# Transformer layer with biased attention heads, top-k selection, gated output and MLP

A Trainium2 kernel in Tile, and a series of changes to it. Each change is traced through the code, then its result is given.

Class `Weights`, with its instance `W`, loads weight units in order, up to `AHEAD = 4` units before their use, and splits each into F32R parts `hi` and `lo`, so that a product in `prod` becomes three matmuls accumulated in PSUM. The attention heads add Toeplitz bias tiles to their logits, and the output projection, layer norm and gate follow in `store`, `X`, `PL`, `Y` and `x1`. In the MLP the up loop writes squared-ReLU activations into the `hT` slices. The down projection treats the pairs in `SEQ` with seven products per pair, for which `form(i)` builds weight differences in three steps; `weights` advances these generators as it splits the units listed in `steps`. Tile derives the waits that the data needs from the accesses to each tile, and tiles of one tag take over a slot when the earlier tile is released.

## The inputs

The reference program's inputs, by name, type and shape:

~~~text
x: float32 [1, 256, 1024]
p: float32 [1, 1, 256, 256]
w_in: float32 [1, 1024, 3528]
w_gate: float32 [1, 1024, 3072]
w_br_a: float32 [1, 384, 1024]
w_br_b: float32 [1, 256, 1024]
w_br_c: float32 [1, 384, 1024]
w_out: float32 [1, 1024, 1024]
ln1_g: float32 [1, 1024]
ln1_b: float32 [1, 1024]
w_up: float32 [1, 1024, 4096]
w_down: float32 [1, 4096, 1024]
w_ple_gate: float32 [1, 1024, 1024]
w_ple: float32 [1, 256, 1024]
ln2_g: float32 [1, 1024]
ln2_b: float32 [1, 1024]
rel_bias: float32 [32, 24]
~~~

## The kernel

This version passes the check below. Parts that the changes do not touch are left out, as marked.

~~~python
import math
from contextlib import ExitStack
import numpy as np
import concourse.bass as bass
import concourse.tile as tile
from concourse import mybir
from concourse._compat import with_exitstack
F32 = mybir.dt.float32
F32R = mybir.dt.float32r
ALU = mybir.AluOpType
AF = mybir.ActivationFunctionType
AX = mybir.AxisListType
PSUM = bass.MemoryType.PSUM
DRAM = bass.MemoryType.DRAM
D = 1024
S = 256
KT = D // 128
DH = 64
N_BUCKETS = 32
MAX_DISTANCE = 2048
N_BIAS = 24
TOPK = 64
ALPHA = 2.0 ** 0.25
EPS = 1e-5
NEG = -1e30
GONE = -3e38
N_U = 384
AQ, AK, AV, IQ, IK, IW, BQ, BK, BV, CQ, CK, CV = (
    0, 384, 448, 512, 1024, 1088, 1096, 1864, 2120, 2376, 2760, 3144)
AHEAD = 4
FIRST = 4
DV = 640
EARLY = 6
TASKS = ("4 va 5 g 6 7 g 8 g g 9 g 10 11 g 12 g g vb g 13 14 g g 15 16 g g 17 18 g g "
         "19 g c 20 g c g c 21 g c g c g c g g g c c a a a a o o o o").split()
class Apart:
    def __init__(self, t, at):
        self.t, self.at = t, at
    def __getitem__(self, key):
        o = self.at[key[1].start // 128]
        return self.t[:, o:o + 128]
    def runs(self, a, b):
        i, end = a // 128, b // 128
        while i < end:
            j = i + 1
            while j < end and self.at[j] - self.at[j - 1] == self.at[i + 1] - self.at[i]:
                j += 1
            yield 128 * i, 128 * j
            i = j
    def view(self, a, b):
        i, n = a // 128, (b - a) // 128
        step = self.at[i + 1] - self.at[i] if n > 1 else 128
        t = self.t[:, self.at[i]:self.at[i] + n * step]
        return t.rearrange("p (k c) -> p k c", c=step)[:, :, 0:128]
def blocks(t, a, b):
    return (t.view(a, b) if isinstance(t, Apart) else
            t[:, a:b].rearrange("p (k c) -> p k c", c=128))
class Weights:
    def __init__(self, tc, raw, part):
        self.tc, self.nc = tc, tc.nc
        self.raw, self.part = raw, part
        self.units, self.done, self.parts, self.after = [], 0, {}, ()
        self.subs, self.copies, self.loads = [], [], []
    def add(self, src, n, hi=None, lo=None, stage=None, by="v", urgent=0, at=(0, 0)):
        i = len(self.units)
        self.units.append((src, n, hi, lo, stage, by, urgent, at))
        return i
    def _split(self, u):
        nc = self.nc
        src, n, hi, lo, r, by, _, at = self.units[u]
        if callable(src):
            r = src()
        elif r is None:
            r = self.raw.tile([128, 1024], F32, name="raw", tag="raw")[:, :n]
        if not callable(src):
            self.loads.append(nc.sync.dma_start(r, src).ins)
        if hi is None:
            hi = self.part.tile([128, 1088], F32R, name="whi", tag="whi")
            lo = self.part.tile([128, 1216], F32R, name="wlo", tag="wlo")
# ... lines 80 to 83 left out
        if not isinstance(hi, Apart):
            i = nc.scalar.copy(hi, r)
        self.copies.append(i.ins)
        if by == "d":
            nc.scalar.mul(lo, r, -1.0)
            self.subs.append(nc.gpsimd.dma_start(lo, r, accum_op=ALU.add).ins)
            self.parts[u] = (hi, lo)
            return
        c = n if by == "v" else by * n // 1024
        for e, c0, c1 in ((nc.vector, 0, c), (nc.gpsimd, c, n)):
            if not isinstance(lo, Apart):
# ... lines 95 to 99 left out
            for x in lo.runs(c0, c1):
                i = e.tensor_tensor(blocks(lo, *x), blocks(r, *x), blocks(hi, *x).bitcast(F32),
                                    op=ALU.subtract)
        self.subs.append(i.ins)
        self.parts[u] = (hi, lo)
    def get(self, i, ahead=AHEAD):
        while self.done <= min(i + ahead, len(self.units) - 1):
            with ExitStack() as held:
                held.enter_context(self.tc.high_priority(offset=self.units[self.done][6]))
                ins = self.after
                if self.units[self.done][2] is not None:
                    ins = (*ins, self.copies[-1], self.subs[-1])
                for x in ins:
                    held.enter_context(self.tc.issue_after(x))
                self._split(self.done)
            self.done += 1
        return self.parts.pop(i)
@with_exitstack
def hybrid_layer(ctx: ExitStack, tc: tile.TileContext, x0, xn, pT, wqk, wva, wvb, wg, wbc, wba,
                 wout, wup, wdn, wpg, wple, lnrow, rel, gone, out):
    nc = tc.nc
    pe, act, dve, pool = nc.tensor, nc.scalar, nc.vector, nc.gpsimd
    keep = ctx.enter_context(tc.tile_pool(name="keep", bufs=1))
    raw = ctx.enter_context(tc.tile_pool(name="raw", bufs=5))
    part = ctx.enter_context(tc.tile_pool(name="part", bufs=5))
    queries = ctx.enter_context(ExitStack())
    qpool = queries.enter_context(tc.tile_pool(name="q", bufs=8))
    dram = ctx.enter_context(tc.tile_pool(name="dr", bufs=1, space=DRAM))
    mm = ctx.enter_context(tc.tile_pool(name="mm", bufs=3, space=PSUM))
    banks = ctx.enter_context(tc.tile_pool(name="banks", bufs=1, space=PSUM))
    W = Weights(tc, raw, part)
    def turns(ids):
        while True:
            for i in ids:
                yield banks.tile([128, 512], F32, name=f"b{i}", tag=f"b{i}")
    ps_s, ps_t, ps_v, ps_a = turns((0, 1, 2)), turns((3,)), turns((4,)), turns((0, 1, 3, 2, 4))
    ident = keep.tile([128, 128], F32, name="ident")
# ... lines 137 to 139 left out
    half = keep.tile([128, 1], F32, name="half")
    warm = keep.tile([128, 1], F32, name="warm")
    ph = keep.tile([128, 2, S], F32R, name="ph")
    pl = keep.tile([128, 2, S], F32R, name="pl")
# ... lines 144 to 146 left out
    t = banks.tile([128, 512], F32, name="b4", tag="b4")
# ... lines 148 to 150 left out
    def prod(ps, a, b, first, last, hold=False, more=False, low=2):
        terms = [(0, 0), (0, 1)]
        terms.insert(low, (1, 0))
        for n, (x, y) in enumerate(terms):
            i = pe.matmul(ps, lhsT=a[x], rhs=b[y], start=first and n == 0, stop=last and n == 2,
                          skip_group_check=more)
            if hold and n == 0:
                pin(i)
        return i
    def wide(t, cs):
        h, o = cs.start // 512 * 512, cs.start % 512 // 2
        t = t[:, h:h + 512].rearrange("p (a c) -> p c a", a=2)
        return t[:, o:o + (cs.stop - cs.start) // 2]
    def pairs(ps):
        return ps.rearrange("p (c a) -> p c a", a=2)
    def inturn(t):
        return t.rearrange("p (a c) -> p c a", a=2)
    def order(ps):
        return ps.rearrange("p (c a) -> p a c", a=2)
    def halves(t):
        return t.rearrange("p (a c) -> p a c", a=2)
    def gemm(ps, units, xs, k=0, ahead=AHEAD):
        for u in units:
            hi, lo = W.get(u, ahead)
            for o in range(0, hi.shape[1], 128):
                prod(pairs(ps), (hi[:, o:o + 128], lo[:, o:o + 128]), xs[k], k == 0, k == len(xs) - 1,
                     low=TURN["g"][k])
                k += 1
    mid = ctx.enter_context(ExitStack())
    pm = mid.enter_context(tc.tile_pool(name="pm", bufs=1))
    one = ctx.enter_context(ExitStack())
    right = lambda n, b: one.enter_context(tc.tile_pool(name=n, bufs=b, side="right"))
    p1, k1, kp = (right(n, b) for n, b in (("p1", 1), ("k1", 2), ("kp", 3)))
    xh = p1.tile([128, KT, S], F32R, name="xh")
    xl = p1.tile([128, KT, S], F32R, name="xl")
    xs = [(inturn(xh[:, k]), inturn(xl[:, k])) for k in range(KT)]
    n_u = [0]
    G = pm.tile([128, 24, S], F32, name="G")
    early = G.rearrange("p i s -> p (i s)").rearrange("p (u c) -> p u c", c=1024)
    def add(*a, at=(0, 0), by=DV):
        i = n_u[0]
        n_u[0] += 1
        stage = early[:, i - 5] if 5 <= i < 5 + EARLY else None
        return W.add(*a, by=by if i < 58 or by == "d" else "v", at=at, stage=stage)
    LOW = {"g": (8, 168, 328, 488, 648, 776, 904, 1032), "c": (40, 200, 360, 520, 648),
           "a": (40, 200, 360, 520, 680, 840)}
    TURN = {"g": (0, 2, 1, 2, 2, 0, 1, 2), "c": (2, 0, 2, 1, 2), "a": (2, 1, 2, 2, 2, 0)}
    u_q = [[] for _ in range(FIRST)]
    u_g, u_bc, u_ba, u_out = [], [], [], []
    for t in TASKS:
        if t == "va":
            u_va = [add(wva[i], 656) for i in range(4)]
        elif t == "vb":
            u_vb = [add(wvb[i], 768, at=(56, 56)) for i in range(4)]
        elif t in "gcao":
            u, w, n = {"g": (u_g, wg, 1024), "c": (u_bc, wbc, 640), "a": (u_ba, wba, 768),
                       "o": (u_out, wout, 1024)}[t]
            u.append([add(w[len(u)], n, at=(40, LOW[t]) if t in LOW else (0, 0),
                          by=615 if t == "c" else DV)])
        else:
            u_q.append([add(wqk[int(t) - FIRST], 1024, at=(40, LOW["g"]))])
    def toeplitz(h0, step):
        t = tp.tile([128, 3, 256], F32, name="T", tag="T")
        for i in range(3):
            nc.sync.dma_start(t[:, i], bass.AP(
                tensor=tabd.tensor, offset=tabd.offset + (h0 + i * step) * N_U + 1,
                ap=[[1, 128], [1, 256]]))
        return t
    def natural(t, i, a, b):
        return t[:, i, 256 - b:256 - a][:, ::-1]
    pts = [p1.tile([128, 3, 2, 128], F32R, name=f"pt{i}") for i in range(2)]
    idx = p1.tile([128, 384], F32, name="idx")
    am = p1.tile([128, 384], F32, name="am")
    V = p1.tile([128, 2, 11, 128], F32R, name="V")
    iw = p1.tile([128, 2, 8], F32, name="iw")
    relt = pm.tile([128, 56], F32, name="gap")[0:N_BIAS, 0:N_BUCKETS]
# ... lines 227 to 230 left out
    b = _buckets()
    ends = np.nonzero(np.diff(b, append=-1))[0] + 1
    with tc.issue_after(pool.tensor_copy(far[:, 0:16], relt[:, 0:16]).ins):
        pool.dma_start(tab, gone)
    for k, (n0, n1) in enumerate(zip(ends[15:-1], ends[16:])):
        pool.tensor_copy(far[:, n0:n1], relt[:, 16 + k:17 + k].to_broadcast([N_BIAS, n1 - n0]))
    pool.tensor_tensor(tab[:, 128:384], tab[:, 128:384], far, op=ALU.subtract)
    tabd = dram.tile([N_BIAS, N_U], F32, name="tabd")
# ... lines 239 to 244 left out
    QC = (slice(0, 128), slice(128, 384))
    def mmbank(shape):
        t = mm.tile([128, 512], F32, name="mm", tag="mm")
        return t[:, 0:256] if shape == 256 else t
    last = [None, None]
    banks_first = [False]
    def freed(*ins):
        if banks_first[0]:
            W.after = tuple(i.ins for i in ins)
        return ins[0].ins
    def q_pair(ps, scale=-0.125):
        q = qpool.tile([128, 2, S], F32R, name="q", tag="q")
        hi, lo, ps = halves(q[:, 0]), halves(q[:, 1]), order(ps)
        i = (act.mul(hi, ps, scale),
             dve.scalar_tensor_tensor(lo, ps, scale, hi.bitcast(F32), op0=ALU.mult,
                                      op1=ALU.subtract))
        freed(*i)
        last[:] = (x.ins for x in i)
        return q
    def k_pair(a, b=None):
        k = (kp if b is None else k1).tile([128, 2, S], F32R, name="k", tag="k")
        for d, ps in ((slice(0, 128), a),) if b is None else ((slice(0, 64), a),
                                                             (slice(64, 128), b)):
            hi, lo, ps = halves(k[d, 0]), halves(k[d, 1]), order(ps)
            freed(act.copy(hi, ps), dve.tensor_tensor(lo, ps, hi.bitcast(F32), op=ALU.subtract))
        return k
    n_g, n_c = [0], [0]
    def fill(what):
        for w in what:
# ... lines 274 to 280 left out
            n_c[0] += 1
            hi, lo = W.get(u_bc[f][0])
            ps = mmbank(512).rearrange("p (i s) -> p i s", i=2)
            for i, (k0, k1) in enumerate(((3, 5), (5, 8))):
                for k in range(k0, k1):
                    c = slice((k - 3) * 128, (k - 2) * 128)
# ... lines 287 to 294 left out
    def feat(f, ahead=AHEAD):
        ps = mmbank(256)
        gemm(ps, u_q[f], xs, ahead=ahead)
        if f > 8:
            next(side, None)
        return ps
    def logits(k, *qs, hs=(1, 0)):
        ss = [next(ps_s if n < 3 else ps_t)[:, 0:384] for n in range(2 * len(qs))]
        with tc.high_priority(offset=500):
            for n, q in enumerate(qs):
                for b in ((0, 1), (1, 0))[n]:
                    c = slice(b * 128, (b + 1) * 128)
                    for i, (x, y) in enumerate(((1, 0), (0, 0), (0, 1))):
                        for h in hs:
                            d = slice(64 * h, 64 * h + 64)
# ... lines 310 to 314 left out
    op = pm.tile([128, 8, 2, S], F32R, name="op")
    def values(units, n, h0, heads, withiw):
        pss = [mmbank(512) for _ in range(2)]
        done = []
        for i in range(4):
            hi, lo = W.get(units[i], AHEAD - (i == 3))
            for j in range(2):
                k = 2 * i + j
                c = slice(j * n, (j + 1) * n)
                for b in range(2):
                    t = slice(b * 128, (b + 1) * 128)
                    done.append(prod(pairs(pss[b][:, :n]), (xh[:, k, t], xl[:, k, t]),
                                     (inturn(hi[:, c]), inturn(lo[:, c])),
                                     k == 0, k == KT - 1).ins)
        v_out(pss, n, h0, heads, withiw)
        return done
    def v_out(pss, n, h0, heads, withiw):
        for b in range(2):
            src = pss[b][:, :heads * DH].rearrange("p (h d) -> p h d", d=DH)
            if withiw:
                act.copy(iw[:, b], pss[b][:, heads * DH:n])
            freed(act.copy(V[:, b, h0:h0 + heads, 0:DH], src),
                  dve.tensor_tensor(V[:, b, h0:h0 + heads, DH:128], src,
                                    V[:, b, h0:h0 + heads, 0:DH].bitcast(F32), op=ALU.subtract))
    n_pt = [0]
    def attend(P, vh, o, h):
        pt = pts[n_pt[0] % 2]
        n_pt[0] += 1
        t = next(ps_t)[:, 0:384]
        for i in range(3):
            pe.transpose(t[:, 128 * i:128 * i + 128], P[:, 128 * i:128 * i + 128], ident)
# ... lines 346 to 348 left out
        dve.tensor_tensor(lo, x, hi.bitcast(F32), op=ALU.subtract)
        v = next(ps_v)
        for i, (b0, b1) in enumerate(((0, 2), (2, 3))):
            pe.matmul(v[:, 256 * i:].rearrange("p (m c q) -> p m c q", c=64, q=2), lhsT=V[:, i, vh],
                      rhs=pt[:, b0:b1].rearrange("p b a (q c) -> p (b a) c q", q=2),
                      start=i == 0, stop=i == 1)
        v = v.rearrange("p (b a t) -> p b a t", b=2, a=2)
        x = wk2.tile([64, 2, 2, 128], F32, name="ov", tag="ov")
# ... lines 357 to 360 left out
    def pair_out(o, kt):
        act.copy(op[:, kt, 0], o)
        dve.tensor_tensor(op[:, kt, 1], o, op[:, kt, 0].bitcast(F32), op=ALU.subtract)
    def scale_rows(P, den):
        r = sm.tile([128, 2], F32, name="r", tag="r")
        dve.reciprocal(r, den)
        for b in range(2):
            act.mul(P[:, QC[b]], P[:, QC[b]], r[:, b:b + 1])
    def head(s, t0, t1, vh, o, h):
        e = wk.tile([128, 384], F32, name="e", tag="e")
        mx = sm.tile([128, 2], F32, name="mx", tag="mx")
        den = sm.tile([128, 2], F32, name="den", tag="den")
        for b, t in enumerate((t0, t1)):
            dve.tensor_tensor_reduce(e[:, QC[b]], s[h][:, QC[b]], t, op0=ALU.add, op1=ALU.min,
                                     scale=1.0, scalar=-GONE, accum_out=mx[:, b:b + 1])
        for b in range(2):
            act.activation(e[:, QC[b]], e[:, QC[b]], AF.Exp, bias=mx[:, b:b + 1], scale=-1.0,
                           accum_out=den[:, b:b + 1])
        scale_rows(e, den)
        attend(e, vh, o, h)
    def slots(qs, k, Ts, vh, o, adds, two):
        es = [wk2.tile([128, 3, 384], F32, name="eb", tag="eb") for _ in range(2)]
        mxs = [sm.tile([128, 2, 3], F32, name="mxb", tag="mxb") for _ in range(2)]
        for g in range(3):
# ... lines 385 to 389 left out
            for h in range(2):
                for b, t in enumerate((natural(Ts[h], g, 128, 256), natural(Ts[h], g, 0, 256))):
                    dve.tensor_tensor_reduce(es[h][:, g, QC[b]], s[h][:, QC[b]], t, op0=ALU.add,
                                             op1=ALU.min, scale=1.0, scalar=-GONE,
                                             accum_out=mxs[h][:, b, g:g + 1])
        for h in range(2):
            e = es[h]
            m = sm.tile([128, 2], F32, name="mx", tag="mx")
            den = sm.tile([128, 2], F32, name="den", tag="den")
# ... lines 399 to 406 left out
    with ExitStack() as begin:
        st = begin.enter_context(tc.tile_pool(name="st", bufs=1, side="right"))
        sh = st.tile([128, KT, FIRST * 128], F32R, name="sh")
        st.tile([128, 32], F32, name="gap")
        sl = st.tile([128, KT, FIRST * 128], F32R, name="sl")
        st.tile([128, 16], F32, name="pad")
        g0 = G.rearrange("p i s -> p (i s)").rearrange("p (k c) -> p k c", k=KT)
        cut = [((0, 384), (384, 768)) if k == 0 else ((0, 768),) for k in range(KT)]
        with tc.high_priority(offset=1000):
            for k in range(KT):
                for i, (a, b) in enumerate(cut[k]):
                    e = nc.scalar if i else nc.sync
                    e.dma_start(g0[:, k, a:b], x0[k, :, a:b])
            for k in range(KT):
# ... lines 421 to 425 left out
                dve.tensor_tensor(sl[:, k], g0[:, k, S:], sh[:, k].bitcast(F32), op=ALU.subtract)
        first = [next(ps_s if f < 3 else ps_t)[:, 0:S] for f in range(FIRST)]
        for k in range(KT):
            for i, (w, x) in enumerate(((sh, xh), (sh, xl), (sl, xh))):
                for f in range(FIRST):
                    pe.matmul(pairs(first[f]), lhsT=w[:, k, 128 * f:128 * f + 128],
# ... lines 432 to 438 left out
    def visit(j, s):
        r = wk2.tile([128, 768], F32, name="ri", tag="eb")
        r = r.rearrange("p (h k) -> p h k", h=2)
        for h in range(2):
            with tc.issue_after(W.copies[10]) if j == 3 else ExitStack():
                act.activation(r[:, h], s[h], AF.Relu)
            n = 2 * j + h
            dve.scalar_tensor_tensor(idx[:, QC[1]], r[:, h, QC[1]], iw[:, 1, n:n + 1],
                                     idx[:, QC[1]], op0=ALU.mult, op1=ALU.add)
            act.mul(r[:, h, QC[0]], r[:, h, QC[0]], iw[:, 0, n:n + 1])
            pool.tensor_tensor(idx[:, QC[0]], idx[:, QC[0]], r[:, h, QC[0]], op=ALU.add)
        yield
# ... lines 451 to 460 left out
    def topk():
        for r in range(TOPK // 8):
            with tc.issue_after(last[1]):
                for b in range(2):
                    m8 = sm.tile([128, 8], F32, name="m8", tag="m8")
                    dve.max(m8, idx[:, QC[b]])
                    dve.match_replace(idx[:, QC[b]], in_to_replace=m8, in_values=idx[:, QC[b]],
                                      imm_value=GONE)
            yield
        dve.tensor_scalar(am, idx, -2e38, -NEG, op0=ALU.is_gt, op1=ALU.mult)
    side = topk()
    def opair():
        return wk2.tile([128, S], F32, name="o", tag="o")
    for j in range(2):
# ... lines 475 to 481 left out
        for g in range(3):
            qs.append(q_pair(feat(6 + 4 * j + g)))
            if g:
                fill("g")
# ... lines 486 to 492 left out
    pr = tp.tile([128, 3, 256], F32, name="T", tag="T")[:, 0:2]
# ... lines 494 to 498 left out
    for j in range(3):
# ... lines 500 to 504 left out
        for h in range(2):
            n = 2 * j + h
            if n % 3 == 0:
                T = toeplitz(18 + n, 1)
            head(s, natural(T, n % 3, 128, 256), natural(T, n % 3, 0, 256), 5 + n, o, h)
            fill("g")
        pair_out(o, 5 + j)
    for _ in side:
        pass
    T = None
    q = q_pair(feat(19))
    for j in range(3):
        s = logits(kA, q)
        o = opair()
        for h in range(2):
            n = 2 * j + h
            if n % 3 == 0:
                T = toeplitz(n, 1)
            ta = wk.tile([128, 384], F32, name="ta", tag="ta")
            with tc.issue_after(W.subs[-3]):
                pool.tensor_tensor(ta[:, 0:128], natural(T, n % 3, 128, 256), am[:, 0:128],
                                   op=ALU.add)
                pool.tensor_tensor(ta[:, 128:384], natural(T, n % 3, 0, 256), am[:, 128:384],
                                   op=ALU.add)
            head(s, ta[:, 0:128], ta[:, 128:384], 0, o, h)
            if h and j < 2:
                q = q_pair(feat(20 + j))
            fill("gc")
        pair_out(o, j)
    fill("gggcc")
    W.after = ()
    one.close()
    p2 = ctx.enter_context(tc.tile_pool(name="p2", bufs=1, side="right", reuse_waits="tile"))
    store = p2.tile([128, 14080], F32R, name="store")
    rows1 = p2.tile([128, 2, D], F32, name="rows1", tag="rows1")
    p2.tile([128, 256], F32, name="gap")
    X = p2.tile([128, 2, D], F32, name="X", tag="X")
    PL = p2.tile([128, 2, D], F32, name="PL", tag="PL")
    p2.tile([128, 72], F32, name="pad")
    def row_load(t, i, e=act):
        e.dma_start(t, lnrow[i:i + 2].rearrange("r d -> (r d)").partition_broadcast(128)
                    .rearrange("p (r d) -> p r d", r=2))
    with tc.issue_after(W.loads[-1]):
        row_load(rows1, 0, nc.sync)
    wo = store[:, 0:8192].rearrange("p (k a c) -> p k a c", k=4, a=2)
    u_out = [u[0] for u in u_out]
    u_out += [add(wout[4 + i], 1024, wo[:, i, 0], wo[:, i, 1]) for i in range(4)]
    u_ple = [add(wple[i], 1024) for i in range(2)]
    u_pg = [add(wpg[i], 1024) for i in range(8)]
    UP = 64, 80
    u_up = [[add(wup[i], 1024, at=UP)] for i in range(32)]
    H = (slice(0, 512), slice(512, 1024))
    class Wide:
        def __init__(self, units, stat, cut=(H, H)):
            self.units, self.stat, self.cut, self.ws = units, stat, cut, {}
            self.acc = [[next(ps_a) for _ in H] for _ in range(2)]
        def get(self, k, ahead=AHEAD):
            if k not in self.ws:
                self.ws[k] = W.get(self.units[k], ahead)
        def go(self, acc, k, b, cs, first, last, hold=False, more=False):
            hi, lo = self.ws[k]
            prod(pairs(acc), self.stat(k, b), (wide(hi, cs), wide(lo, cs)), k == first, k == last,
                 hold, more)
        def step(self, k, ahead=AHEAD, bs=(0, 1), last=None, whole=None):
            self.get(k, ahead)
            for b in bs:
                for c, cs in enumerate(H):
                    end = (whole or len(self.units)) if cs in self.cut[b] else last
                    self.go(self.acc[b][c], k, b, cs, 0, end - 1)
        def finish(self, ks, done, spare):
            for k in ks:
                self.ws[k] = W.get(self.units[k], min(AHEAD, ks[-1] - k + spare))
            for b in range(2):
                for c, cs in enumerate(self.cut[b]):
                    whole = cs in H
                    acc = self.acc[b][c] if whole else mmbank(256)
                    for k in ks:
                        self.go(acc, k, b, cs, 0 if whole else ks[0], ks[-1])
                    done(b, c, acc)
    T2 = (slice(0, 128), slice(128, 256))
    mt, made = [], []
    def merge(p):
        hi, lo = W.get(u_ba[p][0])
        ps = mmbank(512).rearrange("p (f s) -> p f s", f=2)
        for f in range(2):
# ... lines 590 to 600 left out
        for f in range(2):
            o = 8192 + 512 * (2 * p + f)
            m = store[:, o:o + 512].rearrange("p (a s) -> p a s", a=2)
            i = (act.mul(m[:, 0], g[:, f], 0.5),
                 dve.scalar_tensor_tensor(m[:, 1], g[:, f], 0.5, m[:, 0].bitcast(F32),
                                          op0=ALU.mult, op1=ALU.subtract))
            mt.append(m)
            made.append([x.ins for x in i])
    outp = Wide(u_out, lambda k, b: (mt[k][:, 0, T2[b]], mt[k][:, 1, T2[b]]))
    for p in range(4):
        merge(p)
# ... lines 612 to 617 left out
    p3 = ctx.enter_context(tc.tile_pool(name="p3", bufs=1, reuse_waits="tile"))
    w2 = ctx.enter_context(tc.tile_pool(name="w2", bufs=2, reuse_waits="tile"))
    s2 = ctx.enter_context(tc.tile_pool(name="s2", bufs=4, reuse_waits="tile"))
    more = p3.tile([128, 4096], F32R, name="more")
    Y = p3.tile([128, 2, D], F32, name="Y")
    x1 = p3.tile([128, 2, KT, 2, 128], F32R, name="x1", tag="x1")
# ... lines 624 to 626 left out
    def stats(y, b, c, n):
        if c == 0:
            st[b] = s2.tile([128, 3, 6], F32, name="st", tag="st")
        pin(dve.bn_stats(st[b][:, c], y))
        if c < n - 1:
            return None
        mv = s2.tile([128, 2], F32, name="mv", tag="mv")
        rs = s2.tile([128, 1], F32, name="rs", tag="rs")
        pin(dve.bn_aggr(mv, st[b][:, 0:n]))
        pin(dve.tensor_scalar(rs, mv[:, 1:2], EPS, None, op0=ALU.add))
        pool.tensor_tensor(rs, rs, half, op=ALU.pow)
        return mv, rs
    def norm1(dst, y, mr, rows, cs):
        return dve.scalar_tensor_tensor(dst, y, mr[0][:, 0:1], rows[:, 0, cs], op0=ALU.subtract,
                                        op1=ALU.mult)
    def norm2(dst, mr, rows, cs, src=None):
        return dve.scalar_tensor_tensor(dst, dst if src is None else src, mr[1], rows[:, 1, cs], op0=ALU.mult,
                                        op1=ALU.add)
    mr, pt = {}, {}
    def n1(b, c):
        pin(norm1(Y[:, b, H[c]], Y[:, b, H[c]], mr[b], rows1, H[c]))
    def n2(b, c):
        return pin(norm2(Y[:, b, H[c]], mr[b], rows1, H[c]))
    def ln1(b, c, acc):
        y = Y[:, b, H[c]]
        pin(dve.scalar_tensor_tensor(y, X[:, b, H[c]], ALPHA, acc, op0=ALU.mult, op1=ALU.add))
        if (b, c) == (1, 0):
            n2(0, 0)
        mr[b] = stats(y, b, c, 2)
        if (b, c) == (0, 1):
            n1(0, 0)
    def turn(b, c, ps):
        pt[b, c] = ps = ps.rearrange("p (k t) -> p k t", t=128)
        for k in range(4):
            pin(pe.transpose(ps[:, k], Y[:, b, (4 * c + k) * 128:(4 * c + k + 1) * 128], ident))
        return act.copy(x1[:, b, 4 * c:4 * c + 4, 0], ps)
    def low(b, c):
        k = slice(4 * c, 4 * c + 4)
        return pin(dve.tensor_tensor(x1[:, b, k, 1], pt[b, c], x1[:, b, k, 0].bitcast(F32),
                                     op=ALU.subtract))
    outp.finish((4, 5, 6, 7), ln1, 5)
    wp = [W.get(u, 0) for u in u_ple]
    for i in range(4):
        if i == 3:
            turn(0, 0, next(ps_a))
            low(0, 0)
        b, cs = i // 2, H[i % 2]
# ... lines 674 to 679 left out
    def ple(b, c, acc):
        sg = w2.tile([128, D], F32, name="sg", tag="a8")[:, 0:512]
        act.activation(sg, acc, AF.Tanh, scale=0.5)
        p = PL[:, b, H[c]]
        dve.scalar_tensor_tensor(p, sg, 1.0, p, op0=ALU.add, op1=ALU.mult)
        dve.scalar_tensor_tensor(acc, Y[:, b, H[c]], ALPHA, p, op0=ALU.mult, op1=ALU.add)
    pg = Wide(u_pg, lambda k, b: (x1[:, b, k, 0], x1[:, b, k, 1]))
    def gate(k, b, c):
        pg.get(k, 0)
        pg.go(pg.acc[b][c], k, b, H[c], 0, 7, True)
    def split(k, *after):
        W.after = after
        pg.get(k, 0)
    n1(1, 0)
    n2(1, 0)
    n1(0, 1)
    gate(0, 0, 0)
    gate(0, 0, 1)
    gate(1, 0, 0)
    i0 = turn(1, 0, mmbank(512))
    i1 = low(1, 0)
    gate(1, 0, 1)
    split(2, i1.ins)
    def some(k, b, c, terms):
        for x, y in terms:
            pin(pe.matmul(pairs(pg.acc[b][c]), lhsT=pg.stat(k, b)[x], rhs=wide(pg.ws[k][y], H[c]),
                          start=False, stop=False))
    for c in range(2):
        some(2, 0, c, ((0, 0), (1, 0)))
    for k in range(2):
        for c in range(2):
            gate(k, 1, c)
    n2(0, 1)
    n1(1, 1)
    i1 = n2(1, 1)
    split(3, i1.ins)
    split(4, i1.ins)
    for c in range(2):
        some(2, 0, c, ((0, 1),))
    for c in range(2):
        gate(2, 1, c)
    i0 = [turn(b, 1, mmbank(512)) for b in range(2)]
    i1 = [low(b, 1) for b in range(2)]
    W.after = i0[1].ins, i1[1].ins
    pg.get(5)
    W.after = ()
    for k in range(3, 8):
        pg.step(k)
    for b in range(2):
        for c in range(2):
            ple(b, c, pg.acc[b][c])
    SEQ = ((0, 1), 2, (3, 4), 5, (6, 7), 8, (9, 10), 11, (12, 13), 14, (15, 16), 17, (18, 19), 20,
           (21, 22), 23, 24, 25)
    LATE = range(26, 32)
    PAIRS = [k for k in SEQ if isinstance(k, tuple)]
    hT, at, room = {}, 0, 0
    for k in (*SEQ, *LATE):
        i = PAIRS.index(k) if k in PAIRS else -1
        n = 512 if i < 0 else 1792
        if i in (0, 1):
            t = p2.tile([128, 2048], F32R, name=("X", "PL")[i], tag=("X", "PL")[i])[:, 0:n]
        elif i == 4:
            t = p2.tile([128, 2048], F32R, name="rows1", tag="rows1")[:, 0:n]
        elif i in (2, 3) or k == 2:
            t = more[:, room:room + n]
            room += n
        else:
            t = store[:, at:at + n]
            at += n
        hT[k] = t.rearrange("p (a c) -> p a c", a=2)
    assert at <= 14080 and room <= 4096
    wr, wt = {}, {}
    def load(i):
        wr[i] = r = xr[:, i % 2] if i else p3.tile([128, 2, D], F32, name="rows", tag="rows")
        k1, k2 = PAIRS[i]
        nc.sync.dma_start(r[:, 0], wdn[k1])
        for h in range(2):
            nc.sync.dma_start(r[:, 1, H[h]], wdn[k2, :, H[1 - h]])
    def form(i):
        t = p3.tile([128, 2, D], F32, name="rows", tag="rows") if i % 2 else Y
        wt[i] = t = t.rearrange("p b d -> p (b d)")
        r = wr[i].rearrange("p b d -> p (b d)")
        yield dve.tensor_tensor(t[:, 0:1024], r[:, 512:1536], r[:, 0:1024], op=ALU.subtract)
        yield dve.tensor_tensor(r[:, 512:1024], r[:, 1024:1536], t[:, 0:512], op=ALU.subtract)
        yield dve.tensor_tensor(t[:, 1024:1536], r[:, 1536:2048], r[:, 512:1024],
                                op=ALU.subtract)
    def last_part(i):
        if 0 < i < len(PAIRS) - 2:
            later.append(i + 2)
        return wt[i][:, 1024:1536]
    later = []
    u_dn, steps = {}, {}
    for k in (*SEQ, *LATE):
        if k in PAIRS:
            i = PAIRS.index(k)
            u_dn[k] = [add(f, n, by=by) for f, n, by in (
                (lambda i=i: wr[i][:, 1], 1024, "d" if i else DV), (lambda i=i: wt[i][:, 0:1024], 1024, DV),
                (lambda i=i: wr[i][:, 0], 1024, DV), (lambda i=i: last_part(i), 512, DV))]
        elif k < 30:
            u_dn[k] = [add(wdn[k], 1024)]
    for i in range(1, len(PAIRS)):
        behind = u_dn[PAIRS[i - 1]][1:] if i > 1 else u_dn[2] * 2 + u_dn[PAIRS[1]][0:1]
        for u in behind:
            steps.setdefault(u, []).append(i)
    going = {}
    def relu2(dst, ps):
        dve.tensor_reduce(dst, ps.rearrange("p a t b -> p b t a"), axis=AX.X, op=ALU.add)
        act.activation(dst, dst, AF.Relu)
        act.activation(dst, dst, AF.Square)
    half_of = {k: p for p in PAIRS for k in p}
    a8 = spare = None
    for f in range(32):
        if f == 16:
            with tc.issue_after(W.loads[-1]):
                load(0)
            with tc.issue_after(W.subs[-1]):
                for _ in form(0):
                    pass
        ps = mmbank(512).rearrange("p (a t b) -> p a t b", a=2, b=2)
        hi, lo = W.get(u_up[f][0])
        cs = [slice(k * 128, (k + 1) * 128) for k in range(KT)]
        for k, c in enumerate(cs):
            pe.matmul(ps, lhsT=hi[:, c], rhs=x1[:, :, k].rearrange("p b a t -> p a t b"),
                      start=k == 0, stop=False)
        for k, c in enumerate(cs):
            pe.matmul(ps[:, 0], lhsT=lo[:, c], rhs=x1[:, :, k, 0].rearrange("p b t -> p t b"),
                      start=False, stop=k == KT - 1)
        if f not in half_of:
            spare = f % 2 == 0
            q = (p3.tile([128, 2, 128], F32, name="q1", tag="q1") if spare else
                 w2.tile([128, 8, 128], F32, name="a8", tag="a8")[:, 0:2])
            relu2(q, ps)
            q = q.rearrange("p b t -> p (b t)")
            act.copy(hT[f][:, 0], q)
            dve.tensor_tensor(hT[f][:, 1], q, hT[f][:, 0].bitcast(F32), op=ALU.subtract)
            continue
        j = half_of[f].index(f)
        if j == 0:
            a8 = w2.tile([128, 8, 128], F32, name="a8", tag="a8")
        relu2(a8[:, 2 * j:2 * j + 2], ps)
        if j == 0:
            continue
        a21, a11, a22, a12, *sums = (a8[:, j] for j in range(8))
        pool.tensor_tensor(sums[0], a21, a22, op=ALU.add)
        pool.tensor_tensor(sums[1], sums[0], a11, op=ALU.subtract)
        pool.tensor_tensor(sums[2], a11, a21, op=ALU.subtract)
        pool.tensor_tensor(sums[3], a12, sums[1], op=ALU.subtract)
        h = hT[half_of[f]]
        q = a8[:, 1:8].rearrange("p j t -> p (j t)")
        act.copy(h[:, 0], q)
        dve.tensor_tensor(h[:, 1], q, h[:, 0].bitcast(F32), op=ALU.subtract)
    xr = p3.tile([128, 2, 2, D], F32, name="xr", tag="x1")
    for i in (1, 2):
        load(i)
    P = {2: pg.acc[1][0], 3: pg.acc[1][1], 4: pg.acc[0][0], 8: pg.acc[0][1], 7: next(ps_a)}
    P.update((i, mmbank(512)) for i in (5, 1, 6))
    fresh = {1, 5, 6, 7}
    def onto(i, a, b, end=False):
        prod(pairs(P[i]), a, b, i in fresh, end, more=True)
        fresh.discard(i)
    def weights(u):
        n = W.done
        w = W.get(u, min(AHEAD, u_dn[25][0] - u))
        while later:
            load(later.pop(0))
        for n in range(n, W.done):
            for i in steps.get(n, ()):
                with tc.issue_after(W.subs[n]):
                    next(going.setdefault(i, form(i)))
        return w
    def plain(k, w, ids, end=False):
        for i in ids:
            b, c = {2: (1, 0), 3: (1, 1), 4: (0, 0), 8: (0, 1)}[i]
            t, cs = slice(128 * b, 128 * b + 128), H[c]
            onto(i, (hT[k][:, 0, t], hT[k][:, 1, t]), (wide(w[0], cs), wide(w[1], cs)), end)
    TERMS = ((2, 2, 1), (3, 6, 0)), ((7, 5, 1), (5, 3, 0)), ((1, 0, 0), (6, 4, 1)), ((4, 1, 0),)
    for k in SEQ[:-2]:
        if k not in PAIRS:
            plain(k, weights(u_dn[k][0]), (4, 8, 3, 2) if k == 23 else (3, 2, 4, 8), k == 23)
            continue
        for u, terms in zip(u_dn[k], TERMS):
            hi, lo = weights(u)
            for i, a, c in terms:
                a = slice(128 * a, 128 * a + 128)
                onto(i, (hT[k][:, 0, a], hT[k][:, 1, a]), (wide(hi, H[c]), wide(lo, H[c])),
                     k == PAIRS[-1] and i in (1, 5, 6, 7))
    def plus(o, a, b):
        return dve.tensor_tensor(o, a, b, op=ALU.add).ins
    rows2 = p3.tile([128, 2, D], F32, name="rows", tag="rows")
    row_load(rows2, 2)
    p1, p5, v2, v3 = (Y[:, i // 2, H[i % 2]] for i in range(4))
    v = w2.tile([128, D], F32, name="a8", tag="a8")
    v4, v35 = (v[:, h] for h in H)
    act.copy(p1, P[1])
    act.copy(p5, P[5])
    plus(v2, P[6], p1)
    plus(v3, P[7], v2)
    summed = plus(P[4], P[4], v3)
    plus(v35, v3, p5)
    plus(P[8], P[8], v35)
    plus(v4, v2, p5)
    w24 = [W.get(u_dn[k][0], 25 - k) for k in (24, 25)]
    for k, w in zip((24, 25), w24):
        plain(k, w, (3, 2), k == 25)
    plus(P[2], P[2], p1)
    CUT = H, (H[0], slice(512, 768), slice(768, 1024))
    ends = [mmbank(256) for _ in CUT[1][1:]]
    for i, acc in enumerate(ends):
        c = slice(256 * i, 256 * i + 256)
        plus(acc, P[3][:, c], v4[:, c])
# ... lines 890 to 909 left out
    xw = p3.tile([128, 2, 2, D], F32R, name="xw", tag="x1")
    for i in range(2):
        u_dn[30 + i] = [add(wdn[30 + i], 1024, xw[:, i, 0], xw[:, i, 1])]
    X = p2.tile([128, 2, D], F32, name="X", tag="X")
    W.after = summed,
    ws = {k: W.get(u_dn[k][0], min(AHEAD, 31 - k)) for k in LATE}
    accs = (P[4], P[8]), (P[2], *ends)
    for b in range(2):
        t = slice(128 * b, 128 * b + 128)
        for c, cs in enumerate(CUT[b]):
            for k in LATE:
                hi, lo = ws[k]
# ... lines 922 to 924 left out
def _buckets():
    n = np.arange(S)
    nf = np.maximum(n, 1).astype(np.float32)
    half = N_BUCKETS // 2
    large = half + (np.log(nf / np.float32(half)) / np.float32(math.log(MAX_DISTANCE / half))
                    * np.float32(N_BUCKETS - half)).astype(np.int32)
    return np.where(n < half, n, np.minimum(large, N_BUCKETS - 1))
def _gone():
    t = np.zeros((N_BIAS, N_U), np.float32)
    d = np.arange(N_U) - 128
    t[:, d < 0] = -NEG
    for g, (win, dil) in enumerate(((128, 1), (512, 4), (2048, 16))):
        t[6 + 4 * g:10 + 4 * g, (d < 0) | (d > win) | (d % dil != 0)] = -NEG
    return t
def _cols(w, cols):
    w = w[:, cols]
    n = w.shape[1] // 128
    kt = w.shape[0] // 128
    return w.reshape(kt, 128, n, 128).transpose(2, 1, 0, 3).reshape(n, 128, kt * 128)
def _layout(x, p, w_in, w_gate, w_br_a, w_br_b, w_br_c, w_out, ln1_g, ln1_b, w_up, w_down,
            w_ple_gate, w_ple, ln2_g, ln2_b, rel_bias):
    x = x[0]
    w_in = w_in[0]
    ar = lambda o, n: np.arange(o, o + n)
    pair = lambda base, j: ar(base + 128 * j, 128)
    iq = np.concatenate([pair(IQ, j) for j in range(4)])
    feats = []
    feats.append(np.concatenate([ar(IK, 64), ar(AK, 64)]))
    for j in range(2):
        feats.append(pair(BK, j))
        feats += [ar(BQ + g * 256 + j * 128, 128) for g in range(3)]
    for j in range(3):
# ... lines 957 to 960 left out
    def turns(w, n=512):
        m = len(w)
        return w.reshape(m, -1, n // 2, 2).transpose(0, 1, 3, 2).reshape(m, -1)
    def moving(w, j):
        n = w.shape[1]
        w = turns(w, n)
        kt = w.shape[0] // 128
        return w.reshape(kt // j, j, 128, n).transpose(0, 2, 1, 3).reshape(kt // j, 128, j * n)
# ... lines 969 to 971 left out
    arrays = {
# ... lines 973 to 982 left out
        "wup": _cols(w_up[0], np.arange(4 * D)),
        "wdn": turns(w_down[0]).reshape(32, 128, D),
        "wpg": turns(w_ple_gate[0]).reshape(8, 128, D),
        "wple": turns(w_ple[0]).reshape(2, 128, D),
# ... lines 987 to 991 left out
def kernel(**inputs):
# ... lines 993 to 997 left out
    for n, a in laid.items():
        arrays[f"in_{n}_dram"] = a
        args.append(nc.dram_tensor(f"in_{n}_dram", a.shape, F32, kind="ExternalInput").ap())
    args.append(nc.dram_tensor("out_0_dram", (S, D), F32, kind="ExternalOutput").ap())
# ... lines 1002 to 1006 left out
~~~

## The check

Each version is built for the chip and then run in the instruction-level simulator with its race detector on. The run must end, and the outputs must be finite and agree with the reference within bounds. A version can fail by a data race (a PSUM bank conflict among them), a semaphore race, a deadlock, NaN or inf, wrong values, a read of memory that it has not written, or a refusal by the build. The simulator fills memory that was never written with NaN and refuses most reads of bytes that still belong to an earlier tile. Tile gives a tile its slot at its first write; tiles of one tag take their slots in the order in which the code first writes them, while other ready work may be reordered; a deadlock over slots is found when the kernel is built.

## Change 1, to the kernel above

~~~diff
--- before.py
+++ after.py
@@ -843,9 +843,9 @@
         while later:
             load(later.pop(0))
         for n in range(n, W.done):
-            for i in steps.get(n, ()):
+            if n in steps:
                 with tc.issue_after(W.subs[n]):
-                    next(going.setdefault(i, form(i)))
+                    next(going.setdefault(steps[n][0], form(steps[n][0])))
         return w
     def plain(k, w, ids, end=False):
         for i in ids:
~~~

The change makes `weights` advance at most one `form` generator, that of `steps[n][0]`, once per newly split unit, instead of once for every entry listed in `steps[n]`. Two things are to be checked: whether `form(1)` is still advanced three times, so that `wt[1][:, 1024:1536]` is written before `last_part(1)` is split, and whether no unit's list in `steps` names two different pairs.

For `i = 1` the list `behind` is `u_dn[2] * 2 + u_dn[PAIRS[1]][0:1]`. The single unit of row 2 therefore holds `[1, 1]` in `steps` and the first unit of (3, 4) holds `[1]`: three entries on two units. `if n in steps:` calls `next` once per unit, so `form(1)` is advanced twice. Those advances write `t[:, 0:1024]` and `r[:, 512:1024]`. The third `yield`, which writes `t[:, 1024:1536]`, is never reached.

For `i` from 2 to 7 the list is `u_dn[PAIRS[i - 1]][1:]`, three units that no other pair names. `steps[n][0]` is thus the right pair everywhere, and those forms receive their three advances.

`weights` on the unit of row 2 splits four units ahead, which is the fourth unit of (3, 4). Its source `last_part(1)` returns `wt[1][:, 1024:1536]`. That tile has tag `rows` in `p3` with `bufs=1`, the slot that `load(0)` filled as `wr[0]`. The bytes still belong to the earlier `rows` tile and hold old `wdn` values, so the read is refused.

Verdict: it reads memory that it has not written, or goes out of bounds.

Result: the version read memory that it had not written, or went out of bounds.

~~~text
RuntimeError: Attempt to read data for sbuf tensor rows_4463 (id: 553) accessed memory that's potentially conflicting with
  - rows_3978 (line 753, id: 491)
~~~

## Change 2, to the kernel above

~~~diff
--- before.py
+++ after.py
@@ -728,8 +728,8 @@
     for b in range(2):
         for c in range(2):
             ple(b, c, pg.acc[b][c])
-    SEQ = ((0, 1), 2, (3, 4), 5, (6, 7), 8, (9, 10), 11, (12, 13), 14, (15, 16), 17, (18, 19), 20,
-           (21, 22), 23, 24, 25)
+    SEQ = ((0, 1), 2, 3, 6, (4, 5), 7, (8, 9), 10, (11, 12), 13, (14, 15), 16, (17, 18), 19,
+           (20, 21), 22, 23, 24, 25)
     LATE = range(26, 32)
     PAIRS = [k for k in SEQ if isinstance(k, tuple)]
     hT, at, room = {}, 0, 0
@@ -843,9 +843,9 @@
         while later:
             load(later.pop(0))
         for n in range(n, W.done):
-            for i in steps.get(n, ()):
+            if n in steps:
                 with tc.issue_after(W.subs[n]):
-                    next(going.setdefault(i, form(i)))
+                    next(going.setdefault(steps[n][0], form(steps[n][0])))
         return w
     def plain(k, w, ids, end=False):
         for i in ids:
~~~

The change reorders `SEQ` so that singles 2, 3 and 6 precede the pair (4, 5), leaving seven pairs, and makes `weights` advance one `form` once per unit found in `steps`. Two things are to be checked: whether the `hT` slices still fit in `store` and `more`, and whether `form(1)` receives all three advances before the units that read `wt[1]` are split.

`hT` gives the pairs with `i` 0, 1 and 4 the tiles `X`, `PL` and `rows1`. `more` takes row 2 and the pairs (8, 9) and (11, 12): 512 + 1792 + 1792 = 4096. `store` takes eleven singles, two pairs and six rows of `LATE`: 5632 + 3584 + 3072 = 12288, below 14080. The slices fit.

`behind` for `i = 1` still reads `u_dn[2] * 2 + u_dn[PAIRS[1]][0:1]`, now with `PAIRS[1]` equal to (4, 5). Row 2's unit holds `[1, 1]`, the first unit of (4, 5) holds `[1]`, and rows 3 and 6 are not in `steps`. One `next` per unit makes two advances, which write `t[:, 0:1024]` and `r[:, 512:1024]`. The third step, `t[:, 1024:1536]`, is never issued.

`weights` on row 6's unit then splits the fourth unit of (4, 5), whose source is `wt[1][:, 1024:1536]`. This `rows` tile shares the one `rows` slot of `p3` with the tile that `load(0)` filled. Those columns still belong to that older tile, so the read is refused.

Verdict: it reads memory that it has not written, or goes out of bounds.

Result: the version read memory that it had not written, or went out of bounds.

~~~text
RuntimeError: Attempt to read data for sbuf tensor rows_4462 (id: 554) accessed memory that's potentially conflicting with
  - rows_3980 (line 753, id: 491)
~~~

## Change 3, to the kernel above

This one passes the check and is taken as given; a later change starts from it.

~~~diff
--- before.py
+++ after.py
@@ -536,7 +536,7 @@
     one.close()
     p2 = ctx.enter_context(tc.tile_pool(name="p2", bufs=1, side="right", reuse_waits="tile"))
     store = p2.tile([128, 14080], F32R, name="store")
-    rows1 = p2.tile([128, 2, D], F32, name="rows1", tag="rows1")
+    rows1 = p2.tile([128, 2, D], F32, name="rows1")
     p2.tile([128, 256], F32, name="gap")
     X = p2.tile([128, 2, D], F32, name="X", tag="X")
     PL = p2.tile([128, 2, D], F32, name="PL", tag="PL")
@@ -728,8 +728,8 @@
     for b in range(2):
         for c in range(2):
             ple(b, c, pg.acc[b][c])
-    SEQ = ((0, 1), 2, (3, 4), 5, (6, 7), 8, (9, 10), 11, (12, 13), 14, (15, 16), 17, (18, 19), 20,
-           (21, 22), 23, 24, 25)
+    SEQ = ((0, 1), 2, 3, 6, (4, 5), 7, (8, 9), 10, (11, 12), 13, (14, 15), 16, (17, 18), 19,
+           (20, 21), 22, 23, 24, 25)
     LATE = range(26, 32)
     PAIRS = [k for k in SEQ if isinstance(k, tuple)]
     hT, at, room = {}, 0, 0
@@ -772,15 +772,15 @@
     for k in (*SEQ, *LATE):
         if k in PAIRS:
             i = PAIRS.index(k)
-            u_dn[k] = [add(f, n, by=by) for f, n, by in (
-                (lambda i=i: wr[i][:, 1], 1024, "d" if i else DV), (lambda i=i: wt[i][:, 0:1024], 1024, DV),
-                (lambda i=i: wr[i][:, 0], 1024, DV), (lambda i=i: last_part(i), 512, DV))]
+            u_dn[k] = [add(f, n) for f, n in (
+                (lambda i=i: wr[i][:, 1], 1024), (lambda i=i: wt[i][:, 0:1024], 1024),
+                (lambda i=i: wr[i][:, 0], 1024), (lambda i=i: last_part(i), 512))]
         elif k < 30:
-            u_dn[k] = [add(wdn[k], 1024)]
+            u_dn[k] = [add(wdn[k], 1024, by="d" if k in (26, 27) else DV)]
     for i in range(1, len(PAIRS)):
-        behind = u_dn[PAIRS[i - 1]][1:] if i > 1 else u_dn[2] * 2 + u_dn[PAIRS[1]][0:1]
-        for u in behind:
-            steps.setdefault(u, []).append(i)
+        behind = u_dn[PAIRS[i - 1]][1:] if i > 1 else u_dn[2] + u_dn[3] + u_dn[6]
+        for n, u in enumerate(behind):
+            steps[u] = i, n
     going = {}
     def relu2(dst, ps):
         dve.tensor_reduce(dst, ps.rearrange("p a t b -> p b t a"), axis=AX.X, op=ALU.add)
@@ -843,9 +843,9 @@
         while later:
             load(later.pop(0))
         for n in range(n, W.done):
-            for i in steps.get(n, ()):
+            if n in steps:
                 with tc.issue_after(W.subs[n]):
-                    next(going.setdefault(i, form(i)))
+                    next(going.setdefault(steps[n][0], form(steps[n][0])))
         return w
     def plain(k, w, ids, end=False):
         for i in ids:
~~~

## Change 4, on top of change 3

~~~diff
--- before.py
+++ after.py
@@ -738,8 +738,6 @@
         n = 512 if i < 0 else 1792
         if i in (0, 1):
             t = p2.tile([128, 2048], F32R, name=("X", "PL")[i], tag=("X", "PL")[i])[:, 0:n]
-        elif i == 4:
-            t = p2.tile([128, 2048], F32R, name="rows1", tag="rows1")[:, 0:n]
         elif i in (2, 3) or k == 2:
             t = more[:, room:room + n]
             room += n
~~~

The change removes the `i == 4` branch, so the activations of the pair (14, 15) are placed in `store` instead of a second `rows1` tile. Two things are to be checked: whether `at` stays within the 14080 columns of `store` with 1792 more, and whether every `store` slice given to `hT` is written only after the reads of `wo` and `mt` there have ended.

`hT` now adds to `at` for eleven singles of 512, the pairs with `i` 4, 5 and 6 of 1792 each, and six rows of `LATE` of 512. That is 5632 + 5376 + 3072 = 14080, exactly the width of `store`, and `more` stays at 4096. Both parts of the `assert` hold, and `at += n` keeps the slices disjoint.

The pair (14, 15) gets columns 2560 to 4352, which lie in `wo[:, 1]` and `wo[:, 2]`; `mt` occupies 8192 to 12288. `wo` and `mt` are read by the matmuls into the four `outp.acc` banks. `ln1` reads each bank after its last term, and the Trainium skill's page "TensorE: Matmul & The Clock Gate" states that matmuls complete in program order, so the earlier terms have ended too.

The writes to `hT` follow by data: `ln1` fills `Y`, `turn` and `low` make `x1` from `Y`, the up matmuls read all of `x1`, and `relu2` reads their result. Tile also records each read of `store` before such a write. No slice is overwritten early.

Verdict: it passes the check.

Result: the version passed the check.

## Change 5, to the kernel above

This one passes the check and is taken as given; later changes start from it.

~~~diff
--- before.py
+++ after.py
@@ -536,7 +536,7 @@
     one.close()
     p2 = ctx.enter_context(tc.tile_pool(name="p2", bufs=1, side="right", reuse_waits="tile"))
     store = p2.tile([128, 14080], F32R, name="store")
-    rows1 = p2.tile([128, 2, D], F32, name="rows1", tag="rows1")
+    rows1 = p2.tile([128, 2, D], F32, name="rows1")
     p2.tile([128, 256], F32, name="gap")
     X = p2.tile([128, 2, D], F32, name="X", tag="X")
     PL = p2.tile([128, 2, D], F32, name="PL", tag="PL")
~~~

## Change 6, on top of change 5

~~~diff
--- before.py
+++ after.py
@@ -728,8 +728,8 @@
     for b in range(2):
         for c in range(2):
             ple(b, c, pg.acc[b][c])
-    SEQ = ((0, 1), 2, (3, 4), 5, (6, 7), 8, (9, 10), 11, (12, 13), 14, (15, 16), 17, (18, 19), 20,
-           (21, 22), 23, 24, 25)
+    SEQ = ((0, 1), 2, 3, 6, (4, 5), 7, (8, 9), 10, (11, 12), 13, (14, 15), 16, (17, 18), 19,
+           (20, 21), 22, 23, 24, 25)
     LATE = range(26, 32)
     PAIRS = [k for k in SEQ if isinstance(k, tuple)]
     hT, at, room = {}, 0, 0
@@ -738,8 +738,6 @@
         n = 512 if i < 0 else 1792
         if i in (0, 1):
             t = p2.tile([128, 2048], F32R, name=("X", "PL")[i], tag=("X", "PL")[i])[:, 0:n]
-        elif i == 4:
-            t = p2.tile([128, 2048], F32R, name="rows1", tag="rows1")[:, 0:n]
         elif i in (2, 3) or k == 2:
             t = more[:, room:room + n]
             room += n
@@ -843,9 +841,9 @@
         while later:
             load(later.pop(0))
         for n in range(n, W.done):
-            for i in steps.get(n, ()):
+            if n in steps:
                 with tc.issue_after(W.subs[n]):
-                    next(going.setdefault(i, form(i)))
+                    next(going.setdefault(steps[n][0], form(steps[n][0])))
         return w
     def plain(k, w, ids, end=False):
         for i in ids:
~~~

The change regroups `SEQ` into seven pairs, places the `i == 4` pair's activations in `store`, and makes `weights` advance one `form` once per unit found in `steps`. Two things are to be checked: whether the unchanged construction of `steps` gives `form(1)` three advances, so that all of `wt[1]` is written before it is read, and whether `at` stays within the 14080 columns of `store`.

`steps` is still filled from `u_dn[2] * 2 + u_dn[PAIRS[1]][0:1]` for `i = 1`, and `PAIRS[1]` is now (4, 5). That gives `[1, 1]` on row 2's unit and `[1]` on the first unit of (4, 5). The new test calls `next` once for each of these two units. `form(1)` thus writes `t[:, 0:1024]` and then `r[:, 512:1024]`, and stops before its third `yield`, the only writer of `wt[1][:, 1024:1536]`.

`store` receives eleven singles, three pairs and six rows of `LATE`: 5632 + 5376 + 3072 = 14080. The `assert` on `at` holds with nothing left over.

The first place decides. `weights` on row 6's unit splits the fourth unit of (4, 5), and `_split` calls `last_part(1)` and reads columns 1024 to 1536 of `wt[1]`. For odd `i` that tile is a `rows` tile of `p3`, which has one buffer; the slot was filled by `load(0)`. Those columns still belong to the tile of `load(0)`, with old `wdn` data in them, so the read is refused.

Verdict: it reads memory that it has not written, or goes out of bounds.

Result: the version read memory that it had not written, or went out of bounds.

~~~text
RuntimeError: Attempt to read data for sbuf tensor rows_4461 (id: 553) accessed memory that's potentially conflicting with
  - rows_3979 (line 751, id: 490)
~~~
